# A change to a kernel

A Trainium2 kernel in Tile. Each change is traced through the code before it is run; then its result is given, and at the end why.

## The inputs

From the reference program:

~~~python
D_MODEL = 1024
BATCH = 1
SEQ = 256
DEPTH = 2
CTX_LEN = 256
GRID_W = 64
DA_HEADS = 6
DA_DIM = 32
DA_VDIM = 2 * DA_DIM
MLA_HEADS = 6
MLA_NOPE = 64
MLA_ROPE = 32
MLA_VDIM = 64
MLA_Q_RANK = 256
MLA_KV_RANK = 128
RET_HEADS = 4
RET_DIM = 64
RET_CHUNK = 128
DA_WIDTH = DA_HEADS * DA_VDIM
MLA_WIDTH = MLA_HEADS * MLA_VDIM
RET_WIDTH = RET_HEADS * RET_DIM
MIX_WIDTH = DA_WIDTH + MLA_WIDTH + RET_WIDTH
IN_SPLIT_SIZES = (DA_HEADS * 2 * DA_DIM, DA_HEADS * 2 * DA_DIM, DA_HEADS * DA_VDIM,
                  MLA_Q_RANK, MLA_KV_RANK, MLA_ROPE,
                  RET_WIDTH, RET_WIDTH, RET_WIDTH, RET_WIDTH)
IN_COLS = sum(IN_SPLIT_SIZES)
ATTN_ROT_DIM = 32
ROPE_BASE = 10000.0
Q_BLOCK = 128
N_EXPERTS = 16
N_GROUPS = 4
EXPERTS_PER_GROUP = N_EXPERTS // N_GROUPS
TOPK_GROUP = 1
TOP_K = 2
D_EXPERT = 512
ROUTED_SCALE = 1.0
N_MOD = 6
ALPHA = (2 * DEPTH) ** 0.25
BETA = (8 * DEPTH) ** -0.25
LN_EPS = 1e-5
RMS_EPS = 1e-6
~~~

The reference program's inputs, by name, type and shape:

~~~text
x: float32 [1, 256, 1024]
c: float32 [1, 1024]
ctx: float32 [1, 256, 1024]
c_ctx: float32 [1024]
w_ada: float32 [2, 1024, 6144]
b_ada: float32 [2, 6144]
w_in: float32 [2, 1024, 2592]
da_lambda: float32 [2, 4, 32]
da_subln: float32 [2, 64]
mla_q_norm: float32 [2, 256]
mla_w_uq: float32 [2, 256, 576]
mla_kv_norm: float32 [2, 128]
mla_w_ukv: float32 [2, 128, 768]
ret_decay_f: float32 [2, 4]
ret_decay_b: float32 [2, 4]
w_out: float32 [2, 1024, 1024]
ln1_g: float32 [2, 1024]
ln1_b: float32 [2, 1024]
router_w: float32 [1024, 16]
router_b: float32 [16]
exp_w1: float32 [2, 16, 1024, 512]
exp_w3: float32 [2, 16, 1024, 512]
exp_w2: float32 [2, 16, 512, 1024]
ln2_g: float32 [2, 1024]
ln2_b: float32 [2, 1024]
~~~

## The kernel

This version passes the check below. Parts that the changes do not touch are left out, as marked.

~~~python
import math
from contextlib import ExitStack
import numpy as np
import concourse.bass as bass
import concourse.tile as tile
from concourse import mybir
F32 = mybir.dt.float32
F32R = mybir.dt.float32r
BF = mybir.dt.bfloat16
I32 = mybir.dt.int32
AF = mybir.ActivationFunctionType
ALU = mybir.AluOpType
# ... lines 13 to 17 left out
LN_EPS = 1e-5
RMS_EPS = 1e-6
# ... lines 20 to 26 stand in the diff
    "q": [(0, 384)],
    "m": [(1408, 1568), (1152, 1408)],
    "kv": [(1824, 2336)],
    "qg": [(1568, 1824), (2336, 2592)],
# ... lines 31 to 69 left out
    tok = np.arange(256)
# ... lines 71 to 89 left out
    slots = np.array([s for plan in PLANS for s in sum(plan, [])])
# ... lines 91 to 93 left out
    put("beyond", np.tile(128 - caps, (128, 1)))
# ... lines 95 to 98 left out
        self.next = 0
        self.used = 0
        self.tiles = {}
        self.ring_of = {}
        self.rings = []
        self.known = len(aps)
    def add_ring(self, pool, bufs, tag, limit, halves=False, most=None):
        self.rings.append({"pool": pool, "free": bufs, "bufs": bufs, "tag": tag, "limit": limit, "halves": halves})
        self.pump(most)
    def drop_ring(self):
        r = self.rings.pop()
        assert r["free"] == r["bufs"], (r["free"], r["bufs"])
    def pump(self, most=None, after=None):
        end = min(len(self.aps), self.known) if most is None else min(len(self.aps), self.known, self.next + most)
        while self.next < end:
            n = self.next
            for r in reversed(self.rings):
                if r["free"] and n < r["limit"]:
                    break
            else:
                return
            r["free"] -= 1
            if r["halves"]:
                parts = [r["pool"].tile([128, 1024], F32R, tag=t, name=f"w{n}")[:].bitcast(F32) for t in r["tag"]]
            else:
                t = r["pool"].tile([128, 2048], F32, tag=r["tag"], name=f"w{n}", bufs=r["bufs"])
                parts = [t[:, 0:1024], t[:, 1024:2048]]
            if after is not None:
                self.nc.scalar.copy(parts[0][:, 0:1], after)
            src = self.aps[n]
            if isinstance(src, tuple):
                for p, s in zip(parts, src):
                    self.nc.sync.dma_start(p, s() if callable(s) else s)
                self.tiles[n] = parts
            else:
                self.tiles[n] = t[:, :self.widths[n]]
                self.nc.sync.dma_start(self.tiles[n], src() if callable(src) else src)
            self.ring_of[n] = r
            self.next += 1
    def take(self):
        n = self.used
        self.used += 1
        return self.tiles[n]
    def done(self, n=None):
        n = self.used - 1 if n is None else n
        self.tiles.pop(n)
        self.ring_of.pop(n)["free"] += 1
        self.pump()
# ... lines 147 to 159 left out
def build(tc, x_in, ctx_in, wada, win, wout, wexp, wqkv, rw, prm_in, bro_in, lnr, cst_in, out, dbg=None):
# ... lines 161 to 163 left out
    V, A = Engine(nc.vector, load, "V"), Engine(nc.scalar, load, "A")
    G, T, S = nc.gpsimd, nc.tensor, nc.sync
# ... lines 166 to 179 left out
        for _, w in CHUNKS:
# ... lines 181 to 215 left out
    marks = {}
# ... lines 217 to 223 left out
    marks[0] = len(aps)
# ... lines 225 to 229 left out
    marks[1] = len(aps)
    ws = Stream(nc, aps, widths)
    ws.known = marks["known", 0]
    cp = es.enter_context(tc.tile_pool(name="cp", bufs=1))
    ring = es.enter_context(tc.tile_pool(name="ring", bufs=1))
    hlp = es.enter_context(tc.tile_pool(name="hlp", bufs=4))
    ps = es.enter_context(tc.tile_pool(name="ps", bufs=2, space=PS))
# ... lines 237 to 254 left out
    ident = C("ident")
    eps_l = cp.tile([128, 1], F32, name="eps_l")
# ... lines 257 to 261 left out
    tab = cp.tile([128, 1], F32, name="tab")
# ... lines 263 to 265 left out
    def copy(out, in_, eng=None):
        if eng is None:
            n = int(np.prod(out.shape[1:]))
            eng = "A" if load["A"] + n / 1.2 + 170 < load["V"] + n / 0.96 + 70 else "V"
        if eng == "A":
            A.copy(out, in_)
        else:
            V.tensor_copy(out, in_)
    def level():
        load["A"] = load["V"] = 0.0
    def acc():
        return ps.tile([128, 512], F32, tag="acc", name="acc", bufs=2)
    def tpb():
# ... lines 279 to 290 stand in the diff
        T.matmul(o, lhsT=ll, rhs=rh, start=False, stop=stop, skip_group_check=True)
    sc32 = cp.tile([128, 8, 32], F32, name="sc32")
# ... lines 293 to 301 left out
    def scalars(pool):
        sc = pool.tile([128, 512], F32, tag="w5", name="sc", bufs=3)
        tm, t1, t2, t3, ueq = (sc[:, 24 * n:24 * n + 24] for n in range(5))
# ... lines 305 to 312 left out
        A.activation(t1, t1, AF.Exp, scale=-1.0)
        V.tensor_scalar_add(t2, t1, 1.0)
        A.activation(t3, t2, AF.Ln)
        V.tensor_scalar(ueq, t2, 1.0, None, op0=ALU.is_equal)
# ... lines 317 to 333 left out
    hsc = cp.tile([128, 2, 8, 2], F32, name="hsc")
# ... lines 335 to 338 left out
        box = {}
# ... lines 340 to 363 left out
    def gains(name, l):
        return R(name).rearrange("p (l k) -> p l k", l=2)[:, l]
# ... lines 366 to 374 left out
        tp = tpb()
# ... lines 376 to 387 left out
                V.scalar_tensor_tensor(hsc[:, 0, :, s], m[:, 1, :, s], 1.0, gains("ln2g", l - 1), op0=ALU.add,
                                       op1=ALU.mult)
                V.scalar_tensor_tensor(hsc[:, 1, :, s], m[:, 1, :, s], 1.0, gains("ln2b", l - 1), op0=ALU.add,
                                       op1=ALU.mult)
                V.tensor_add(hsc[:, 1, :, s], hsc[:, 1, :, s], m[:, 0, :, s])
    def row(dst, l, a, s):
        src = rowd[l][(a * 2 + s) * 8:(a * 2 + s) * 8 + 8, :]
        nc.scalar.dma_start(dst, bass.AP(tensor=src.tensor, offset=src.offset, ap=[[0, 128], [1, 1024]]))
    def spread(dst, src, q0, scale=1.0):
# ... lines 397 to 408 left out
    def lnrow(dst, which, l, queue=None):
        src = lnr[which, l]
        (queue or nc.scalar).dma_start(dst, bass.AP(tensor=src.tensor, offset=src.offset, ap=[[0, 128], [1, 1024]]))
    class Norm:
        def __init__(self, pool, n, bufs=2):
# ... lines 414 to 428 left out
    def rope(z, dst, cn, sn, heads, rot, pool):
        for i in range(2):
            src = z(i).rearrange("p (h d) -> p h d", d=rot)
            d = dst(i).rearrange("p (h d) -> p h d", d=rot)
            t = pool.tile([128, 512], F32, tag="w5", name="ropt", bufs=3)
            t = t[:, :heads * rot].rearrange("p (h d) -> p h d", d=rot)
            cb = C(cn)[:, rot * i:rot * i + rot].unsqueeze(1).to_broadcast([128, heads, rot])
            for o in range(2):
                sb = C(sn)[:, rot * i + o:rot * i + rot:2].unsqueeze(1).to_broadcast([128, heads, rot // 2])
                G.tensor_tensor(t[:, :, o::2], src[:, :, 1 - o::2], sb, op=ALU.mult)
            G.tensor_tensor(d, src, cb, op=ALU.mult)
            G.tensor_tensor(d, d, t, op=ALU.add)
    class Mix:
        def __init__(self, l):
            self.stack = ExitStack()
            self.pool = self.stack.enter_context(tc.tile_pool(name=f"mx{l}", bufs=1, side="right"))
        def pair(self, nm, w):
            p = self.pool
            h = p.tile([128, 8, w], F32R, tag="A", name=nm + "H")
            l1 = p.tile([128, 3, w], F32R, tag="B1", name=nm + "L1")
            l2 = p.tile([128, 5, w], F32R, tag="B2", name=nm + "L2")
            return h, [(l1, 0, 3), (l2, 3, 8)]
    def low(parts, k, n=1):
        for t, a, b in parts:
            if a <= k and k + n <= b:
                return t[:, k - a:k - a + n]
        return None
    def h_block(hH, hL, src, s, bufs_of, between=None):
        c = slice(256 * s, 256 * s + 256)
        for g in range(4):
# ... lines 459 to 465 left out
            hf = bufs_of(g)
            for kk in range(2):
                k = 2 * g + kk
                r = tp[:, 256 * kk:256 * kk + 256]
                if kk:
                    V.tensor_scalar(hf[:, kk], r, hsc[:, 0, k, s:s + 1], hsc[:, 1, k, s:s + 1], op0=ALU.mult, op1=ALU.add)
                else:
                    A.activation(hf[:, kk], r, AF.Identity, bias=hsc[:, 1, k, s:s + 1], scale=hsc[:, 0, k, s:s + 1])
            A.copy(hH[:, 2 * g:2 * g + 2, c], hf)
            for kk in range(2):
# ... lines 476 to 482 stand in the diff
        tiles = range(NT)
# ... lines 484 to 499 stand in the diff
                    o = sbig()
                    os_ = [o[:, 0:n], o[:, 512:512 + n]]
                else:
                    os_ = [acc()[:, :n] for _ in range(2)]
                box["pairs"] += 1
                for k in range(8):
                    h, lo = pieces[k // 2]
                    c = (k % 2) * w
                    for j in range(2):
# ... lines 509 to 516 stand in the diff
        project("k", 384)
# ... lines 518 to 524 stand in the diff
        V.memset(ss, 1.0)
        for i in range(4):
            junk = at.tile([128, 512], F32, name="junk", tag="w5", bufs=3)
# ... lines 528 to 534 left out
        A.activation(ss, ss, AF.Sqrt)
        for i in range(4):
            V.tensor_scalar_mul(zm[:, i, 0:128], zm[:, i, 0:128], ss[:, 0, i:i + 1])
# ... lines 538 to 546 stand in the diff
            sgm = at.tile([128, 512], F32, name="sgm", tag="w5", bufs=3)
# ... lines 548 to 553 stand in the diff
            for _ in range(n):
                if bg:
                    bg.pop(0)()
        kT = mx.tile([96, 6, 512], F32, tag="A", name="kT")
# ... lines 558 to 585 left out
                kt_ = at.tile([128, 6, 96], F32, tag="tok", name="ktok", bufs=3)
# ... lines 587 to 599 left out
                qf = at.tile([128, 6, 96], F32, tag="tok", name="qtok", bufs=3)
# ... lines 601 to 612 left out
                    r = at.tile([128, 6, 96], F32, tag="tok", name="qrtok", bufs=3)
# ... lines 614 to 632 left out
        sums = at.tile([128, NT, 16], F32, name="sums")
# ... lines 634 to 637 left out
            sq = at.tile([128, 512], F32, tag="w5", name="sq", bufs=3)
# ... lines 639 to 651 left out
            wide = at.tile([128, 512], F32, tag="w5", name="wide", bufs=3)
# ... lines 653 to 662 left out
        def scores_max(o, nkeys, scale):
# ... lines 664 to 667 left out
            P = at.tile([128, 2, 512], F32, tag="P", name="P", bufs=3)
# ... lines 669 to 674 left out
        def pv(ATs, vt, vcol, kts, dst):
            o = acc()
            for n, kt in enumerate(kts):
                for e in range(2):
# ... lines 679 to 712 stand in the diff
            nk = 512 if s == 0 else 256
            ATs = []
            for hd in range(2):
                row_ = 2 * b + hd
                AT = at.tile([128, 4, 256], F32, tag="AT", name="AT", bufs=2)
                for qt in range(2):
# ... lines 719 to 721 left out
                    for m in range(2):
                        c0 = 512 * m
# ... lines 724 to 731 left out
                    v, mxv, P = scores_max(o, nk, sc_da)
# ... lines 733 to 738 left out
                    V.scalar_tensor_tensor(P[:, 0, :nk], P[:, 1, :nk], s2, P[:, 0, :nk], op0=ALU.mult, op1=ALU.add)
                    to_keys(AT, qt, P[:, 0], nk // 128)
                    fill(per)
# ... lines 742 to 748 stand in the diff
                stack(b + 1)
            if not last:
                da(b, 1)
        while len(bg) > n_all - n_latent:
# ... lines 753 to 755 left out
        dx = hlp.tile([128, 2, 512], F32, tag="wh", name="dx")
# ... lines 757 to 766 left out
        for d_, (lp, lgx, tab, pc) in enumerate(((lpf, lgf, "cp1", "rp"), (lpb, lgb, "cm", "p"))):
# ... lines 768 to 774 left out
        for dst, src, c0 in ((rkT, zkv, 0), (rqT, zqg, 0), (gT, zqg, 256)):
# ... lines 776 to 789 left out
        jobs = [(0, 2), (0, 3), (1, 3), (1, 2), (0, 0), (1, 1)]
        for n, (d_, i) in enumerate(jobs):
            kz = at.tile([128, 4, 64], F32, tag="tok", name="kz", bufs=3)
# ... lines 793 to 801 left out
        stt = hlp.tile([128, 1024], F32, tag="wl", name="ST")
# ... lines 803 to 812 left out
        for i in tiles:
            if i % 2 == 0:
                ar = at.tile([128, 1024], F32, tag="AT", name="AR", bufs=2)
            AR.append(ar[:, 512 * (i % 2):512 * (i % 2) + 512].rearrange("p (h t) -> p h t", h=4))
            o = sbig()
            for h in range(4):
                r0 = 64 * (h % 2)
                c0 = 512 * (h % 2) + 128 * (h // 2)
# ... lines 821 to 825 left out
        for p_ in range(2):
            o = acc()
            for i in tiles:
# ... lines 829 to 835 left out
                for e in range(2):
                    T.matmul(oc[64 * e:64 * e + 64], lhsT=zkv[:, i, 256 + 128 * p_ + 64 * e:320 + 128 * p_ + 64 * e],
                             rhs=AR[i][:, 2 * e + p_], start=False, stop=True, skip_group_check=True)
            copy(mix[:, 6 + p_, :], o[:, :W])
            mean_square(6 + p_)
# ... lines 841 to 846 stand in the diff
            for e in range(2):
                h = 2 * hp + e
                o = sbig()
                for qt in range(2):
                    c0 = 512 * qt
# ... lines 852 to 859 left out
                v, mxv, P = scores_max(o, nk, sc_mla)
# ... lines 861 to 863 left out
                AT = at.tile([128, 4, 256], F32, tag="AT", name="AT", bufs=2)
# ... lines 865 to 882 left out
        while bg:
            fill(1)
        V.reciprocal(Rr[:, :, 14:16], sums[:, :, 14:16])
# ... lines 886 to 896 stand in the diff
                for k in range(4):
                    T.transpose(tp[:, 128 * k:128 * k + 128], xT[:, 4 * n + k, 128 * i:128 * i + 128], ident)
                copy(x2[:, i, 512 * n:512 * n + 512], tp)
    mixer = Mix(0)
    at_stack = ExitStack()
    at = at_stack.enter_context(tc.tile_pool(name="at0", bufs=1, side="right"))
    xs = []
    for i in range(4):
        t = at.tile([128, 1024], F32, tag="P" if i < 3 else "AT", name="xs", bufs=3 if i < 3 else 2)
# ... lines 906 to 911 left out
    hH, hL = mixer.pair("h", 512)
# ... lines 913 to 918 stand in the diff
        W = NT * 128
        tiles = range(NT)
        ns = 1 if last else 2
        if l:
# ... lines 923 to 929 stand in the diff
        def wout_half(pool, tags):
# ... lines 931 to 937 stand in the diff
        for b in by_time:
            copy(mH[:, b, :], mix[:, b, :])
            V.tensor_sub(low(mL, b)[:, 0], mix[:, b, :], mH[:, b, :].bitcast(F32))
        at_stack.close()
# ... lines 942 to 946 left out
        lnp = lns.enter_context(tc.tile_pool(name=f"lnp{l}", bufs=1))
# ... lines 948 to 954 left out
        wo = wos.enter_context(tc.tile_pool(name=f"wo{l}", bufs=4, side="right"))
# ... lines 956 to 964 left out
        tp = tpb()
# ... lines 966 to 975 left out
        rbs = ExitStack()
# ... lines 977 to 982 left out
            xT = lnp.tile([128, 8, 128], F32, tag="xT", name="xT", bufs=2)
# ... lines 984 to 1035 left out
        def small(name, shape, dt=F32):
            return rp_.tile([128] + shape, dt, name=name)
# ... lines 1038 to 1041 left out
            ab = lnp.tile([128, 2, 8], F32, name="ab")
# ... lines 1043 to 1057 left out
        lo_ = small("lo", [NT * 4, 2])
# ... lines 1059 to 1061 left out
        g2 = small("g2", [NT * 4])
# ... lines 1063 to 1066 left out
        V.tensor_tensor(g2, g2, g3, op=ALU.max)
# ... lines 1068 to 1114 left out
            V.tensor_tensor(t, t, bc("beyond"), op=ALU.mult)
# ... lines 1116 to 1124 left out
        V.tensor_tensor(s256, key.unsqueeze(1).to_broadcast(bc3), key.unsqueeze(2).to_broadcast(bc3), op=ALU.is_gt)
        V.reduce_sum(rank, s256, axis=AX.X)
# ... lines 1127 to 1135 left out
        _, regs = nc.values_load_multi_w_load_instructions(
            eidi[0:1, 0:16], engines=[mybir.EngineType.SP], min_val=0, max_val=NE - 1,
            skip_runtime_bounds_check_because="the numbers of the sixteen experts")
        slot_expert.update({(l, s): r for s, r in enumerate(regs)})
        ws.known = marks[l]
# ... lines 1141 to 1148 left out
        ex = exs.enter_context(tc.tile_pool(name=f"ex{l}", bufs=1))
# ... lines 1150 to 1158 left out
        def tiles_beyond():
            nxf = small("nxf", [1])
            V.reduce_sum(nxf, VX.rearrange("p m e -> p (m e)"), axis=AX.X)
            nxi = small("nxi", [1], I32)
            V.tensor_copy(nxi, nxf)
            return nc.values_load(nxi[0:1, 0:1], min_val=0, max_val=16 * NM,
                                  skip_runtime_bounds_check_because="at most so many tiles for each expert")
# ... lines 1166 to 1229 left out
        halves = [slice(512 * n, 512 * n + 512) for n in range(2)]
        plan = PLANS[l]
        NX = len(plan)
        Os, OTs, gms, xs_of, us, ys_of = {}, {}, {}, {}, {}, {}
        only_pe = {mybir.EngineType.PE}
# ... lines 1235 to 1256 left out
            def take(dst):
                for n, (_, p0, np_) in enumerate(plan[t]):
                    V.tensor_copy(dst[p0:p0 + np_], o[p0:p0 + np_, 2 * n:2 * n + 1])
# ... lines 1260 to 1273 left out
        def wsplit(raw):
            h = hlp.tile([128, 1024], F32R, tag="wh", name="wh")
            lo = hlp.tile([128, 1024], F32R, tag="wl", name="wl")
            A.copy(h, raw)
            c = 1024 - PF
            V.tensor_tensor(lo[:, :c], raw[:, :c], h[:, :c].bitcast(F32), op=ALU.subtract)
            G.tensor_tensor(lo[:, c:], raw[:, c:], h[:, c:].bitcast(F32), op=ALU.subtract)
            return h, lo
# ... lines 1282 to 1311 left out
        def hidden(t):
# ... lines 1313 to 1316 left out
            uH = ex.tile([128, 4, 128], F32R, tag="uH", name="uH", bufs=2)
            d = uH.rearrange("p k t -> p (k t)")
            if len(plan[t]) == 1:
                uL = ex.tile([128, 4, 128], F32R, tag="uL", name="uL", bufs=2)
                A.copy(d, tp)
                V.tensor_sub(uL.rearrange("p k t -> p (k t)"), tp, d.bitcast(F32))
                us[t] = uH, uL
# ... lines 1324 to 1333 stand in the diff
                        raw = ws.take()
                    h, lo = wsplit(raw[:, 1024 * (kk % 2):1024 * (kk % 2) + 1024])
                    mm6([(o[:, halves[n]], uH[:, kk, :], uL[:, kk, :], h[:, halves[n]], lo[:, halves[n]])
                         for n in range(2)], kk == 0, kk == 3, (0, 1, 2))
                    if kk % 2:
                        ws.done()
# ... lines 1340 to 1345 stand in the diff
                        for r0, r1, e in groups(t):
                            T.matmul(o[r0:r1, halves[n]], lhsT=u[:, kk, r0:r1], rhs=raw[e][:, halves[n]],
                                     start=(kk == 0), stop=(kk == 3), skip_group_check=True)
# ... lines 1349 to 1366 stand in the diff
        gates_of()
        cnt = small("cnt", [16])
# ... lines 1369 to 1375 left out
        def at_slots():
            by_slot(cnt, pp[:, 16 * NT:16 * NT + 16])
            for i in tiles:
                by_slot(gts[:, i, :, 0], gt[:, i])
            end = small("end", [16])
            V.tensor_tensor(end, cnt, CL("thr"), op=ALU.is_gt)
            V.tensor_tensor(end, end, CL("beyond"), op=ALU.mult)
# ... lines 1383 to 1390 stand in the diff
            for n in range(2):
                nc.scalar.dma_start(gains1[8 * n:8 * n + 8], lnr[n, l].rearrange("(k c) -> k c", c=128))
            def first_gain(which, op):
                lr = ex.tile([128, 1024], F32, name="lr")
# ... lines 1395 to 1415 left out
            def combine(j, n, dst):
                yH, yL = ys_of[j][n]
                for i in tiles:
                    oc = acc()
                    OT = OTs[j][:, 128 * i:128 * i + 128]
                    T.matmul(oc, lhsT=OT, rhs=yH, start=True, stop=False, skip_group_check=True)
                    T.matmul(oc, lhsT=OT, rhs=yL, start=False, stop=True, skip_group_check=True)
                    d = dst(i)[:, halves[n]]
                    V.tensor_add(d, d, oc)
            def combines(j):
                return [lambda n=n: combine(j, n, lambda i: f[:, i]) for n in range(2)]
# ... lines 1427 to 1437 left out
            with tc.manual_schedule(engines=only_pe):
# ... lines 1439 to 1461 left out
                for n in range(2):
                    combine(NX - 1, n, lambda i: x1[:, i])
            rows2 = ring2.tile([128, 2048], F32, tag="w", name="rows2", bufs=RB[l][1])
            g2r, b2r = rows2[:, 0:1024], rows2[:, 1024:2048]
            lnrow(g2r, 2, l, S)
# ... lines 1467 to 1473 stand in the diff
                for i in tiles:
                    T.transpose(gp[:, 128 * i:128 * i + 128], O[i], ident)
# ... lines 1476 to 1480 left out
                xo = ex.tile([128, 8, 128], F32, name="xo", tag="x", bufs=2)
                pick(xo, O)
                yy = sbig()
                beyond_products((xo[:, 0:4], xo[:, 4:8]), ei, yy, from_ring)
                for n in range(2):
                    yo = ex.tile([128, 512], F32, tag="yH", name="yo", bufs=2)
# ... lines 1487 to 1502 left out
        else:
            tmpi = small("tmpi", [1])
            NXG = 3
# ... lines 1506 to 1546 left out
                        t = tile2("uL", "t")[:, 0]
# ... lines 1548 to 1552 left out
            def combine(t, k, share=False):
                c = slice(128 * (k % 4), 128 * (k % 4) + 128)
                oc = acc()
                for n, y in enumerate(ys_of[t][k // 4]):
                    T.matmul(oc, lhsT=y[:, c], rhs=OTs[t], start=(n == 0), stop=(n == 1), skip_group_check=True)
# ... lines 1558 to 1565 stand in the diff
            with tc.manual_schedule(engines=only_pe):
                for t in range(2):
                    ones_at(t)
                    lists(t)
# ... lines 1570 to 1576 stand in the diff
                tokens(0)
                for t in range(NX):
                    steps = combines(t - 2) if t > 1 else [[] for _ in range(4)]
# ... lines 1580 to 1586 left out
                    more = [[], [lambda t=t: lists(t + NXG)], [], [lambda t=t: to_tokens(t + NXG)]]
                    if t + NXG >= NX:
                        more = [[]] * 4
                    if t:
                        down(t - 1, more)
                    else:
# ... lines 1593 to 1599 stand in the diff
                    V.tensor_scalar(O[i], C("iota"), pj[:, i:i + 1], None, op0=ALU.is_equal)
                ll = acc()
# ... lines 1602 to 1605 left out
                ot = rp_.tile([128, W], F32R, tag="OT", name="ot", bufs=NXG + 3)[:].bitcast(F32)
                transposed_ones(ot, O)
# ... lines 1608 to 1620 stand in the diff
                x = xT[:, s, k]
                T.matmul(means[s], lhsT=mean_of.to_broadcast([128, 128]), rhs=x, start=(k == 0), stop=(k == 7),
                         skip_group_check=True)
                if k == 0:
                    sums[s] = ex.tile([128, 256], F32, name=f"sums{s}")
                sq = tile2("uH", "sq")[:, 0] if k else sums[s]
# ... lines 1627 to 1692 stand in the diff
_IN = ["x_in", "ctx_in", "wada", "win", "wout", "wexp", "wqkv", "rw", "prm", "bro", "lnr", "cst"]
def layout(i):
# ... lines 1695 to 1700 left out
    parts = []
# ... lines 1702 to 1730 left out
def kernel(**inputs):
# ... lines 1732 to 1735 left out
    args = [nc.dram_tensor(f"in_{n}_dram", arrays[n].shape, F32, kind="ExternalInput").ap() for n in _IN]
    args.append(nc.dram_tensor("out_0_dram", (256, 1024), F32, kind="ExternalOutput").ap())
# ... lines 1738 to 1741 left out
~~~

## The check

Each version is built for the chip and then run in the instruction-level simulator with its race detector on. The run must end, and the outputs must be finite and agree with the reference within bounds. A version can fail by a data race, a semaphore race, a deadlock, NaN or inf, wrong values, a read of memory that it has not written, or a refusal by the build. The simulator fills memory that was never written with NaN and refuses most reads of bytes that still belong to an earlier tile. Tile gives a tile its slot at its first write; tiles of one tag take their slots in the order in which the code first writes them, while other ready work may be reordered; a deadlock over slots is found when the kernel is built.

## Change 1, to the kernel above

~~~diff
--- before.py
+++ after.py
@@ -20,7 +20,7 @@
 LAM_INIT = [0.8 - 0.6 * math.exp(-0.3 * l) for l in range(DEPTH)]
 NE = 16
 BIG = 8192.0
-CHUNKS = [("q", 384), ("k", 384), ("v", 384), ("m", 416), ("kv", 512), ("qg", 512)]
+CHUNKS = [("q", 384), ("k", 384), ("v", 384), ("m", 416), ("qg", 512), ("kv", 512)]
 CHUNK_COLS = {
     "k": [(384, 768)],
     "v": [(768, 1152)],
@@ -279,12 +279,23 @@
         return ps.tile([128, 512], F32, tag="tp", name="tp", bufs=2)
     def sbig():
         return ps.tile([128, 1024], F32, tag="s", name="s", bufs=2)
-    def split(raw, n, pool=None, tags=("wh", "wl"), sub=None):
-        h = (pool or hlp).tile([128, 1024], F32R, tag=tags[0], name=tags[0])
-        lo = (pool or hlp).tile([128, 1024], F32R, tag=tags[1], name=tags[1])
-        A.copy(h[:, :n], raw)
+    def split(raw, n, pool=None, tags=("wh", "wl"), sub=None, high=None, into=None):
+        h, lo = into() if into else ((pool or hlp).tile([128, 1024], F32R, tag=t, name=t) for t in tags)
+        if high is None:
+            A.copy(h[:, :n], raw)
+        else:
+            high.tensor_copy(h[:, :n], raw)
         (sub or V).tensor_tensor(lo[:, :n], raw, h[:, :n].bitcast(F32), op=ALU.subtract)
         return h[:, :n], lo[:, :n]
+    def split_win(w, sub=(None, None), into=None):
+        pieces = []
+        for half in range(2):
+            raw = ws.take()
+            for q in range(2):
+                pieces.append(split(raw[:, 2 * q * w:2 * q * w + 2 * w], 2 * w, sub=sub[half],
+                                    into=(into or {}).get(2 * half + q)))
+            ws.done()
+        return pieces
     def mm3(o, lh, ll, rh, rl, start, stop):
         T.matmul(o, lhsT=lh, rhs=rh, start=start, stop=False, skip_group_check=True)
         T.matmul(o, lhsT=lh, rhs=rl, start=False, stop=False, skip_group_check=True)
@@ -476,7 +487,7 @@
                 k = 2 * g + kk
                 (G if kk else V).tensor_tensor(low(hL, k)[:, 0, c], hf[:, kk], hH[:, k, c].bitcast(F32),
                                                op=ALU.subtract)
-    def attention(l, mx, at, hH, hL, mix):
+    def attention(l, mx, at, hH, hL, mix, ready=()):
         last = l == DEPTH - 1
         NT = 2 if last else 4
         W = NT * 128
@@ -484,16 +495,15 @@
         level()
         z = {}
         box = {"pairs": 0}
-        def project(name, w):
+        def project(name, w, into=None, between=None):
             nt = NT if name in ("q", "qg") else 4
             t = at.tile([128, nt, w], F32, name="z" + name, tag="z" + name)
             z[name] = t
-            pieces = []
-            for half in range(2):
-                raw = ws.take()
-                for q in range(2):
-                    pieces.append(split(raw[:, 2 * q * w:2 * q * w + 2 * w], 2 * w, sub=G if l and name == "q" and half else V))
-                ws.done()
+            pieces = list(ready) if name == "q" else []
+            if not pieces:
+                pieces = split_win(w, into=into)
+            if between is not None:
+                box["between"] = between()
             for p_ in range(nt // 2):
                 n = 160 if name == "m" and last and p_ else w
                 if box["pairs"] % 2:
@@ -509,8 +519,47 @@
                         i = 2 * p_ + j
                         mm3(os_[j], hH[:, k, 128 * i:128 * i + 128], low(hL, k)[:, 0, 128 * i:128 * i + 128],
                             h[:, c:c + n], lo[:, c:c + n], k == 0, k == 7)
+                    if between is not None:
+                        next(box["between"], None)
                 for j in range(2):
                     copy(t[:, 2 * p_ + j, :n], os_[j])
+        stacks = {}
+        def stack_steps(b):
+            if b not in stacks:
+                KK = [hlp.tile([128, 2, 512], F32R, tag="wh", name="KK") for _ in range(2)]
+                QF = [hlp.tile([128, 2, 512], F32R, tag="wl", name="QF") for _ in range(2)]
+                QR = at.tile([128, 4, 256], F32R, tag="QR", name="QR", bufs=1)
+                stacks[b] = (KK, QF, [QR[:, 0:2], QR[:, 2:4]])
+            KK, QF, QR = stacks[b]
+            jobs = [(KK, 128 * i, z["k"][:, i], False) for i in range(2)]
+            for i in range(2):
+                jobs += [(QF, 128 * i, z["q"][:, i], True), (KK, 256 + 128 * i, z["k"][:, 2 + i], False)]
+            if not last:
+                jobs += [(QF, 256 + 128 * i, z["q"][:, 2 + i], True) for i in range(2)]
+            jobs += [(QR, 128 * i, qrot[:, i], True) for i in range(2)]
+            parts = {}
+            def prepare(n):
+                dst, c0, src, isq = jobs[n]
+                s4 = parts[n] = at.tile([128, 4, 4, 32], F32R, tag="tok", name="s4", bufs=3)
+                sv = src[:, 128 * b:128 * b + 128].rearrange("p (h d) -> p h d", d=32)
+                sv = sv.unsqueeze(2).to_broadcast([128, 4, 2, 32])
+                hi_, lo_ = (s4[:, :, 0::2], s4[:, :, 1::2]) if isq else (s4[:, :, 0:2], s4[:, :, 2:4])
+                A.copy(hi_, sv)
+                (G if n % 3 else V).tensor_tensor(lo_, sv, hi_.bitcast(F32), op=ALU.subtract)
+            def turn(n):
+                dst, c0, src, isq = jobs[n]
+                s4 = parts.pop(n)
+                tp = tpb()
+                for h in range(4):
+                    T.transpose(tp[:, 128 * h:128 * h + 128], s4[:, h].rearrange("p r d -> p (r d)").bitcast(F32), ident)
+                t2 = tp.rearrange("p (g h t) -> p g h t", g=2, t=128)
+                for g in range(2):
+                    copy(dst[g][:, :, c0:c0 + 128], t2[:, g])
+            return [lambda n=n: prepare(n) for n in range(len(jobs))], [lambda n=n: turn(n) for n in range(len(jobs))]
+        def stack(b):
+            for prepare, turn in zip(*(rest.pop(b, None) or stack_steps(b))):
+                prepare()
+                turn()
         qrot = at.tile([128, 2, 384], F32, name="qrot")
         project("q", 384)
         rope(lambda i: z["q"][:, i], lambda i: qrot[:, i], "C2d", "S2d", 12, 32, at)
@@ -518,7 +567,7 @@
         rope(lambda i: z["k"][:, i], lambda i: z["k"][:, i], "C2d", "S2d", 12, 32, at)
         project("v", 384)
         if last:
-            second_norm(0)
+            second_norm(0, at)
         project("m", 416)
         zm = z["m"]
         ss = at.tile([128, 2, 4], F32, name="ss")
@@ -538,9 +587,6 @@
             if i in tiles:
                 V.tensor_scalar_mul(zm[:, i, 160:416], zm[:, i, 160:416], ss[:, 1, i:i + 1])
         rope(lambda i: zm[:, i, 128:160], lambda i: zm[:, i, 128:160], "C2d", "S2d", 1, 32, at)
-        project("kv", 512)
-        zkv = z["kv"]
-        rope(lambda i: zkv[:, i, 0:256], lambda i: zkv[:, i, 0:256], "C2r", "S2r", 4, 64, at)
         project("qg", 512)
         zqg = z["qg"]
         for i in tiles:
@@ -548,6 +594,39 @@
             A.activation(sgm[:, :256], zqg[:, i, 256:512], AF.Sigmoid)
             V.tensor_mul(zqg[:, i, 256:512], zqg[:, i, 256:512], sgm[:, :256])
         rope(lambda i: zqg[:, i, 0:256], lambda i: zqg[:, i, 0:256], "C2r", "S2r", 4, 64, at)
+        spare = [mix[:, 2 * n:2 * n + 2].rearrange("p a t -> p (a t)").bitcast(F32R) for n in range(4)] if not last else [
+            mix[:, 4 * n:4 * n + 4].rearrange("p a t -> p (a t)").bitcast(F32R) for n in range(2)]
+        def in_at(*tags):
+            return lambda: [at.tile([128, 1024], F32R, tag=t, name="w" + t, bufs=3 if t == "P" else 2) for t in tags]
+        def in_mix(n):
+            return lambda: spare[n:n + 2]
+        into = {2: in_at("P", "P"), 3: in_at("P", "AT")}
+        into.update({1: in_mix(0)} if last else {0: in_mix(0), 1: in_mix(2)})
+        def first_stacks():
+            prepare, turn = stack_steps(0)
+            n0 = len(turn)
+            more = stack_steps(1)
+            prepare += more[0][:-2]
+            turn += more[1][:-2]
+            rest[1] = more[0][-2:], more[1][-2:]
+            for _ in range(2):
+                prepare.pop(0)()
+            yield
+            while turn:
+                for _ in range(per_step):
+                    if prepare:
+                        prepare.pop(0)()
+                    if turn:
+                        turn.pop(0)()
+                yield
+        rest = {}
+        per_step = 2 if last else 1
+        with tc.manual_schedule(engines={mybir.EngineType.PE}):
+            project("kv", 512, into, first_stacks)
+            for _ in box["between"]:
+                pass
+        zkv = z["kv"]
+        rope(lambda i: zkv[:, i, 0:256], lambda i: zkv[:, i, 0:256], "C2r", "S2r", 4, 64, at)
         level()
         bg = []
         def fill(n):
@@ -679,34 +758,6 @@
                     T.matmul(o[64 * e:64 * e + 64, :256], lhsT=vt[:, kt, vcol + 64 * e:vcol + 64 * e + 64],
                              rhs=ATs[e][:, n, :], start=(n == 0), stop=(n == len(kts) - 1), skip_group_check=True)
             copy(dst, o[:, :256])
-        stacks = {}
-        def stack(b):
-            if b not in stacks:
-                KK = [hlp.tile([128, 2, 512], F32R, tag="wh", name="KK") for _ in range(2)]
-                QF = [hlp.tile([128, 2, 512], F32R, tag="wl", name="QF") for _ in range(2)]
-                QR = at.tile([128, 4, 256], F32R, tag="QR", name="QR", bufs=1)
-                stacks[b] = (KK, QF, [QR[:, 0:2], QR[:, 2:4]])
-            KK, QF, QR = stacks[b]
-            jobs = []
-            for i in range(2):
-                jobs += [(QR, 128 * i, qrot[:, i], True), (KK, 128 * i, z["k"][:, i], False)]
-            for i in range(2):
-                jobs += [(QF, 128 * i, z["q"][:, i], True), (KK, 256 + 128 * i, z["k"][:, 2 + i], False)]
-            if not last:
-                jobs += [(QF, 256 + 128 * i, z["q"][:, 2 + i], True) for i in range(2)]
-            for n, (dst, c0, src, isq) in enumerate(jobs):
-                s4 = at.tile([128, 4, 4, 32], F32R, tag="tok", name="s4", bufs=3)
-                sv = src[:, 128 * b:128 * b + 128].rearrange("p (h d) -> p h d", d=32)
-                sv = sv.unsqueeze(2).to_broadcast([128, 4, 2, 32])
-                hi_, lo_ = (s4[:, :, 0::2], s4[:, :, 1::2]) if isq else (s4[:, :, 0:2], s4[:, :, 2:4])
-                A.copy(hi_, sv)
-                (G if n % 2 else V).tensor_tensor(lo_, sv, hi_.bitcast(F32), op=ALU.subtract)
-                tp = tpb()
-                for h in range(4):
-                    T.transpose(tp[:, 128 * h:128 * h + 128], s4[:, h].rearrange("p r d -> p (r d)").bitcast(F32), ident)
-                t2 = tp.rearrange("p (g h t) -> p g h t", g=2, t=128)
-                for g in range(2):
-                    copy(dst[g][:, :, c0:c0 + 128], t2[:, g])
         sc_da = 32 ** -0.5
         def da(b, s):
             KK, QF, QR = stacks[b]
@@ -742,7 +793,6 @@
                 ATs.append(AT)
             pv(ATs, z["v"], 128 * b, range(4) if s == 0 else (2, 3), mix[:, b, 256 * s:256 * s + 256])
         per = 1
-        stack(0)
         for b in range(3):
             da(b, 0)
             if b < 2:
@@ -841,6 +891,7 @@
             G.tensor_tensor(mix[:, 6 + p_, :], mix[:, 6 + p_, :], gT[:, p_, :], op=ALU.mult)
             fill(1)
         sc_mla = 96 ** -0.5
+        level()
         def mla(hp, s):
             nk = 512 if s == 0 else 256
             ATs = []
@@ -886,11 +937,13 @@
         rescale(5)
         dump(f"mix{l}", mix)
     x1t = {}
-    def second_norm(l):
+    def second_norm(l, pool):
         xT, x2 = x1t["T"][:, 0], x1t["t"]
+        g = pool.tile([128, 512], F32, tag="w5", name="g2", bufs=3)
+        for n, name in enumerate(("ln2g", "ln2b")):
+            V.tensor_copy(g[:, 8 * n:8 * n + 8], gains(name, l))
         for k in range(8):
-            V.tensor_scalar(xT[:, k], xT[:, k], gains("ln2g", l)[:, k:k + 1], gains("ln2b", l)[:, k:k + 1], op0=ALU.mult,
-                            op1=ALU.add)
+            V.tensor_scalar(xT[:, k], xT[:, k], g[:, k:k + 1], g[:, 8 + k:9 + k], op0=ALU.mult, op1=ALU.add)
         for i in range(2):
             for n in range(2):
                 tp = tpb()
@@ -913,6 +966,7 @@
     for s in range(2):
         h_block(hH, hL, xs[2 * s:2 * s + 2], s,
                 lambda g: at.tile([128, 2, 256], F32, tag="w5", name="hf", bufs=3))
+    ready = ()
     for l in range(DEPTH):
         last = l == DEPTH - 1
         NT = 2 if last else 4
@@ -923,7 +977,7 @@
             at_stack = ExitStack()
             at = at_stack.enter_context(tc.tile_pool(name=f"at{l}", bufs=1, side="right"))
         mix = at.tile([128, 8, W], F32, name="mix")
-        attention(l, mixer.pool, at, hH, hL, mix)
+        attention(l, mixer.pool, at, hH, hL, mix, ready)
         level()
         mH, mL = mixer.pair("m", W)
         pieces = []
@@ -931,7 +985,7 @@
             for half in range(2):
                 raw = ws.take()
                 for q in range(2):
-                    pieces.append(split(raw[:, 1024 * q:1024 * q + 1024], 1024, pool, tags))
+                    pieces.append(split(raw[:, 1024 * q:1024 * q + 1024], 1024, pool, tags, V if pool else G, high=None if pool else G))
                 ws.done()
         wout_half(None, ("wh", "wl"))
         by_time = (0, 1, 2, 6, 7, 3, 4, 5)
@@ -1324,10 +1378,35 @@
             else:
                 copy(d.bitcast(F32), tp)
                 us[t] = uH[:].bitcast(F32)
-        def down(t, between=((),) * 4, final=None):
-            o = sbig()
+        def down(t, between=((),) * 4, final=None, pieces=None):
             u = us.pop(t)
+            ys_of[t] = []
+            def parts_of(src, n):
+                yH = ex.tile([128, 512], F32R, tag="yH", name="yH", bufs=2)
+                yL = ex.tile([128, 512], F32R, tag="yL", name="yL", bufs=2)
+                if final is not None:
+                    ym = ex.tile([128, 512], F32, tag="u", name="ym", bufs=2)
+                    V.tensor_mul(ym, src, final[:, halves[n]])
+                    src = ym
+                A.copy(yH, src)
+                V.tensor_sub(yL, src, yH.bitcast(F32))
+                ys_of[t].append((yH, yL))
+            if pieces is not None:
+                uH, uL = u
+                for n in range(2):
+                    o = sbig()[:, 0:512]
+                    for kk in range(4):
+                        h, lo = pieces[kk]
+                        for j, (lh, r) in enumerate(((uH, h), (uH, lo), (uL, h))):
+                            T.matmul(o, lhsT=lh[:, kk, :], rhs=r[:, halves[n]], start=(kk == 0 and j == 0),
+                                     stop=(kk == 3 and j == 2), skip_group_check=True)
+                        if kk % 2:
+                            for s in between[2 * n + kk // 2]:
+                                s()
+                    parts_of(o, n)
+                return
             if len(plan[t]) == 1:
+                o = sbig()
                 uH, uL = u
                 for kk in range(4):
                     if kk % 2 == 0:
@@ -1340,6 +1419,7 @@
                     for s in between[kk]:
                         s()
             else:
+                o = sbig()
                 for kk in range(4):
                     raw = ws.take()
                     for n in range(2):
@@ -1349,18 +1429,8 @@
                     ws.done()
                     for s in between[kk]:
                         s()
-            ys_of[t] = []
             for n in range(2):
-                yH = ex.tile([128, 512], F32R, tag="yH", name="yH", bufs=2)
-                yL = ex.tile([128, 512], F32R, tag="yL", name="yL", bufs=2)
-                src = o[:, halves[n]]
-                if final is not None:
-                    ym = ex.tile([128, 512], F32, tag="u", name="ym", bufs=2)
-                    V.tensor_mul(ym, src, final[:, halves[n]])
-                    src = ym
-                A.copy(yH, src)
-                V.tensor_sub(yL, src, yH.bitcast(F32))
-                ys_of[t].append((yH, yL))
+                parts_of(o[:, halves[n]], n)
         def from_ring():
             t = ringb.tile([128, 2048], F32, tag="w", name="wo", bufs=RB[l][0])
             return t[:, 0:1024], t[:, 1024:2048]
@@ -1383,8 +1453,9 @@
             V.tensor_tensor(end, end, cnt, op=ALU.add)
             for m in range(NM):
                 V.tensor_scalar(VX[:, m, :], end, 128.0 * (m + 1), None, op0=ALU.is_gt)
+            return tiles_beyond()
         if last:
-            at_slots()
+            beyond = at_slots()
             f = x1t["f"]
             G.memset(f, 0.0)
             gains1 = ex.tile([16, 128], F32, name="gains1")
@@ -1467,7 +1538,7 @@
             lnrow(b2r, 3, l, S)
             for _ in range(3):
                 ws.drop_ring()
-            with tc.For_i(0, tiles_beyond(), 1):
+            with tc.For_i(0, beyond, 1):
                 ei, pj, gj = next_beyond()
                 gp = acc()
                 O = [ones_beyond(i, pj) for i in tiles]
@@ -1558,8 +1629,6 @@
                 add_to_stream(k, oc, share)
             def tile2(tag, name):
                 return ex.tile([128, 2, 256], F32, tag=tag, name=name, bufs=2)
-            def from_hlp():
-                return [hlp.tile([128, 1024], F32R, tag=t, name="wo")[:].bitcast(F32) for t in ("wh", "wl")]
             def combines(t):
                 return [[lambda k=k: combine(t, k) for k in (2 * q, 2 * q + 1)] for q in range(4)]
             level()
@@ -1570,7 +1639,7 @@
                 ws.pump(after=gms[1])
                 for t in range(2):
                     to_tokens(t)
-                at_slots()
+                beyond = at_slots()
                 ones_at(2)
                 lists(2)
                 to_tokens(2)
@@ -1593,7 +1662,14 @@
                         for x in sum(more, []):
                             x()
                 hidden(NX - 1)
-            with tc.For_i(0, tiles_beyond(), 1):
+                pieces = []
+                for c in range(2):
+                    raw = ws.take()
+                    pieces += [wsplit(raw[:, 1024 * q:1024 * q + 1024]) for q in range(2)]
+                    ws.done()
+            for _ in range(2):
+                ws.drop_ring()
+            with tc.For_i(0, beyond, 1):
                 ei, pj, gj = next_beyond()
                 O = [rp_.tile([128, 128], F32, tag="O", name="O", bufs=2 * NT) for _ in tiles]
                 for i in tiles:
@@ -1608,13 +1684,16 @@
                 xo = ex.tile([128, 8, 128], F32R, tag="xH", name="xo")[:].bitcast(F32)
                 place(xo, xg[0])
                 yy = sbig()
-                beyond_products((xo[:, 0:4], xo[:, 4:8]), ei, yy, from_hlp)
+                beyond_products((xo[:, 0:4], xo[:, 4:8]), ei, yy, from_ring)
                 yo = ex.tile([128, 8, 128], F32R, tag="xL", name="yo")[:].bitcast(F32)
                 V.tensor_scalar_mul(yo, yy.rearrange("p (k c) -> p k c", c=128), gpl)
                 for k in range(8):
                     oc = acc()
                     T.matmul(oc, lhsT=yo[:, k], rhs=ot, start=True, stop=True)
                     add_to_stream(k, oc)
+            ws.rings[0]["limit"] = 10 ** 9
+            ws.known = marks["known", 1]
+            ws.pump()
             means = [tpb()[:, 0:256] for _ in range(2)]
             sums = {}
             def stats_of(s, k):
@@ -1627,66 +1706,83 @@
                 A.activation(sq, x, AF.Square)
                 if k:
                     (G if s else V).tensor_tensor(sums[s], sums[s], sq, op=ALU.add)
-            with tc.manual_schedule(engines=only_pe):
-                down(NX - 1, combines(NX - 2))
-                for k in range(8):
-                    combine(NX - 1, k, True)
-                    if k:
-                        stats_of(0, k - 1)
-                stats_of(0, 7)
-                for k in range(8):
-                    stats_of(1, k)
-            for _ in range(2):
-                ws.drop_ring()
-            ws.rings[0]["limit"] = 10 ** 9
-            ws.known = marks["known", 1]
-            ws.pump()
-            A.activation(tab, sums[0][:, 0:1], AF.Sqrt, bias=eps_l, scale=0.0)
-            stats = []
-            st = sbig()
-            for s in range(2):
-                row_ = small(f"mean{s}", [256])
+            abs_, stats, norm = {}, {}, {}
+            def by_token(s):
+                row_ = ex.tile([128, 256], F32, name=f"mean{s}")
                 A.copy(row_[0:1], means[s][0:1])
-                o = st[:, 512 * s:512 * s + 4]
+                norm[s] = sbig()
+                o = norm[s][:, 0:4]
                 for i in range(2):
                     c = slice(128 * i, 128 * i + 128)
                     T.matmul(o[:, i:i + 1], lhsT=row_[0:1, c], rhs=one[0:1], start=True, stop=True, skip_group_check=True)
                     T.matmul(o[:, 2 + i:3 + i], lhsT=sums[s][:, c], rhs=mean_of, start=True, stop=True, skip_group_check=True)
-                mv = small(f"mv{s}", [4])
-                ab_ = small(f"ab{s}", [2, 2])
+                mv = ex.tile([128, 4], F32, name=f"mv{s}")
+                ab_ = abs_[s] = ex.tile([128, 2, 2], F32, name=f"ab{s}")
                 V.tensor_copy(mv, o)
                 V.tensor_tensor(ab_[:, 0], mv[:, 0:2], mv[:, 0:2], op=ALU.mult)
                 V.scalar_tensor_tensor(ab_[:, 0], mv[:, 2:4], LN_EPS, ab_[:, 0], op0=ALU.add, op1=ALU.subtract)
                 V.reciprocal(ab_[:, 0], ab_[:, 0])
                 A.activation(ab_[:, 0], ab_[:, 0], AF.Sqrt)
                 V.scalar_tensor_tensor(ab_[:, 1], mv[:, 0:2], -1.0, ab_[:, 0], op0=ALU.mult, op1=ALU.mult)
-                tp = acc()
+            def on_partitions(s):
+                tp = norm[s] = norm[s][:, 512:1024]
                 for a in range(2):
                     for i in range(2):
                         c = 256 * a + 128 * i
-                        T.matmul(tp[:, c:c + 128], lhsT=ab_[:, a, i:i + 1].to_broadcast([128, 128]), rhs=ident,
+                        T.matmul(tp[:, c:c + 128], lhsT=abs_[s][:, a, i:i + 1].to_broadcast([128, 128]), rhs=ident,
                                  start=True, stop=True, skip_group_check=True)
-                r = tile2("yH", "r")
-                A.copy(r.rearrange("p a t -> p (a t)"), tp)
-                stats.append(r)
-            rbs.close()
-            mixer = Mix(l + 1)
-            hH, hL = mixer.pair("h", 512)
-            for s in range(2):
-                c = slice(256 * s, 256 * s + 256)
-                for g in range(4):
-                    x = xT[:, s, 2 * g:2 * g + 2]
+                stats[s] = tile2("yH", "r")
+                A.copy(stats[s].rearrange("p a t -> p (a t)"), tp)
+            with tc.manual_schedule(engines={mybir.EngineType.DVE, mybir.EngineType.PE}):
+                down(NX - 1, combines(NX - 2), pieces=pieces)
+                for k in range(8):
+                    combine(NX - 1, k, True)
+                    if k:
+                        stats_of(0, k - 1)
+                stats_of(0, 7)
+                for k in range(2):
+                    stats_of(1, k)
+                A.activation(tab, sums[0][:, 0:1], AF.Sqrt, bias=eps_l, scale=0.0)
+            ready = split_win(CHUNKS[0][1], (G, None))
+            with tc.manual_schedule(engines={mybir.EngineType.DVE, mybir.EngineType.PE, mybir.EngineType.Activation}):
+                by_token(0)
+                for k in range(2, 6):
+                    stats_of(1, k)
+                on_partitions(0)
+                for k in range(6, 8):
+                    stats_of(1, k)
+            with tc.manual_schedule(engines={mybir.EngineType.DVE, mybir.EngineType.Activation}):
+                rbs.close()
+                mixer = Mix(l + 1)
+                hH, hL = mixer.pair("h", 512)
+                hfs = {}
+                def normalise(n, s, k0, k1):
+                    x = xT[:, s, k0:k1]
+                    sh = [128, k1 - k0, 256]
+                    src = norm[s].rearrange("p (a t) -> p a t", a=2) if (n, s) == (0, 0) else stats[s]
                     for a, op in ((0, ALU.mult), (1, ALU.add)):
-                        (G if g % 2 and a else V).tensor_tensor(x, x, stats[s][:, a:a + 1].to_broadcast([128, 2, 256]), op=op)
-                    hf = tile2(("u", "uH", "uL")[g % 3], "hf")
-                    for kk in range(2):
-                        k = 2 * g + kk
-                        A.activation(hf[:, kk], x[:, kk], AF.Identity, bias=hsc[:, 1, k, s:s + 1], scale=hsc[:, 0, k, s:s + 1])
-                    A.copy(hH[:, 2 * g:2 * g + 2, c], hf)
-                    for kk in range(2):
-                        k = 2 * g + kk
-                        (G if kk else V).tensor_tensor(low(hL, k)[:, 0, c], hf[:, kk], hH[:, k, c].bitcast(F32),
-                                                       op=ALU.subtract)
+                        (G if n > 1 and n % 2 and a else V).tensor_tensor(x, x, src[:, a:a + 1].to_broadcast(sh), op=op)
+                def modulate(n, s, k0, k1):
+                    hf = hfs[n] = tile2(("u", "uH", "uL")[n % 3], "hf")
+                    for k in range(k0, k1):
+                        A.activation(hf[:, k - k0], xT[:, s, k], AF.Identity, bias=hsc[:, 1, k, s:s + 1],
+                                     scale=hsc[:, 0, k, s:s + 1])
+                    A.copy(hH[:, k0:k1, 256 * s:256 * s + 256], hf[:, 0:k1 - k0])
+                def lower(n, s, k0, k1):
+                    for k in range(k0, k1):
+                        (G if k % 2 else V).tensor_tensor(low(hL, k)[:, 0, 256 * s:256 * s + 256], hfs[n][:, k - k0],
+                                                          hH[:, k, 256 * s:256 * s + 256].bitcast(F32), op=ALU.subtract)
+                jobs = [(0, 0, 1), (0, 1, 2)] + [(s, k, k + 2) for s in range(2) for k in range(0, 8, 2) if s or k]
+                normalise(0, *jobs[0])
+                for n, j in enumerate(jobs):
+                    modulate(n, *j)
+                    if n + 1 < len(jobs):
+                        normalise(n + 1, *jobs[n + 1])
+                    lower(n, *j)
+                    if n == 0:
+                        by_token(1)
+                    if n == 1:
+                        on_partitions(1)
         exs.close()
         hps.close()
     es.close()
~~~

### Trace

1. Hunks in the diff's order.
 - `CHUNKS`: "qg" moves in front of "kv".
 - `split` gains `high` and `into`. The new `split_win` takes two ring tiles and makes four (h, lo) pairs, by default in `hlp` tags "wh" and "wl".
 - `attention` and `project`: `ready`, `into` and `between` arguments. `between` is a generator stepped once per k.
 - `stack_steps`: stack building is cut into `prepare` (tag "tok", 3 slots) and `turn` (PSUM tag "tp", 2 slots; writes `hlp` tiles KK/QF and `at` tile QR).
 - `second_norm(0, at)`: gains are copied into a "w5" tile.
 - "kv" is projected after "qg", inside `manual_schedule` on PE, with weights in `mix`, "P", "AT" and `hlp`, and with the stacks interleaved.
 - The old `stack` and `stack(0)` go; an extra `level()` is added before `mla`.
 - `wout_half` splits partly on GpSimd.
 - `down` gains `pieces`, with one `sbig` per half; `parts_of` is factored out.
 - `at_slots` returns `tiles_beyond()`.
 - Layer 0: final weights are split before the loop, rings are dropped earlier, and `from_hlp` becomes `from_ring`.
 - Layer 0 tail: statistics, normalisation and `ready` are re-ordered.

2. CHUNKS order. Does the stream deliver the right chunk? The calls run q, k, v, m, qg, kv, and the stream is filled by `for _, w in CHUNKS:`. Both orders now agree. "qg" and "kv" both have width 512.

3. `split` and `ready`. `list(ready) if name == "q" else []` gives an empty list in layer 0, so `split_win(w, into=into)` runs. In layer 1 the four pairs come from `split_win(CHUNKS[0][1], (G, None))`, with w = 384 and each 768 columns wide. `h[:, c:c + n]` reaches 768. `high.tensor_copy` on G reads and writes SBUF only, so the rule in the Trainium skill's PSUM page that GpSimd cannot touch PSUM is not at stake.

4. `down(NX - 1, ..., pieces=pieces)`. Can yH run out of its two slots? `between[2 * n + kk // 2]` runs combines k = 0..3 of tile NX-2 before `parts_of(o, 0)`, and k = 4..7 before `parts_of(o, 1)`. `ys_of[t][k // 4]` thus frees entry 0 before the first new yH and entry 1 before the second. It closes.

5. Layer 0 loop. The four `wsplit` pairs fill all four "wh" and four "wl" slots across the loop. `beyond_products(..., from_ring)` no longer needs `hlp`, so no slot is missing there. The lines that create `ringb` are left out.

6. Tail statistics. `means` holds both "tp" slots. `down`, `combine`, `by_token` and `on_partitions` use `sbig` and `acc` only. `norm[0]` and `norm[1]` are the two "s" slots. `o` lies in columns 0:4 and the second use in 512:1024, one bank each. mean, mv and ab moved to `ex`, so `rbs.close()` before `by_token(1)` does no harm. The growth in `ex` is about 2 KiB; its total cannot be formed from the printed lines.

7. `second_norm`. `g[:, 0:16]` is written by two copies before the scalar reads `g[:, k:k + 1]` and `g[:, 8 + k:9 + k]`. It closes.

8. Destinations of the kv pieces. In layer 0, `{0: in_mix(0), 1: in_mix(2)}` uses spare[0..3], each 2 × 512 = 1024 columns, and pieces 2 and 3 use three P and one AT. No kv piece is in `hlp`. In the last layer W = 256, so spare has two entries of 4 × 256 = 1024 columns, and `{1: in_mix(0)}` covers piece 1 only. Key 0 is absent, so piece 0 gets `into=None`: one "wh" and one "wl" slot of `hlp`.

9. Count of `hlp` slots during kv; the pool has `bufs=4`. Each stack makes two KK ("wh") and two QF ("wl") tiles, 4 KiB per partition each, the size of a weight piece.
 - Layer 0: 2 + 2 = 4. It fits once the qg pieces are free, and PE has read those before kv.
 - Last layer: piece 0 (1) + stack 0 (2) + stack 1 (2) = 5 of 4 for "wh", and likewise for "wl".
 Stack 0 is read by `da(0, ...)` only after the projection, so the fifth tile can only take piece 0's slot.

10. When is piece 0 free? "kv" has nt = 4, so p_ = 0, 1. Piece 0 is `pieces[k // 2]` for k = 0, 1, and is read last at p_ = 1, k = 1. That is step 10 of the 16 k steps, and generator call 10 follows it.

11. When is the fifth tile first written? In the last layer a stack has 2 + 4 + 2 = 8 jobs: KK, KK, QF, KK, QF, KK, QR, QR. The turn list holds 8 + 6 = 14. Call 1 runs two prepares and yields. With `per_step = 2 if last else 1`, call 2 does turns 1 and 2, call 3 turns 3 and 4, call 4 turns 5 and 6, and call 5 turns 7 and 8. Call 6, after p_ = 0, k = 5, does turns 9 and 10; call 7, after k = 6, does turns 11 and 12.
 Turn 9 is stack 1's first KK job. `copy(dst[g][:, :, c0:c0 + 128], t2[:, g])` for g = 0 takes the fourth "wh" slot; for g = 1 it needs a fifth. Piece 0 is still owed the PE reads of step 9 (p_ = 1, k = 0) and step 10.

12. Does PE get past the wait? The copy for g = 1 runs on ACT or DVE and does not itself block PE. It does keep turn 9's `tp` alive. Turn 10 (KK, i = 1) takes the other "tp" slot, and its g = 1 copy targets the same KK tile without a slot. Turn 11 (QF) calls `tpb()`: both "tp" slots are held. Its transposes cannot start until turn 9's copy for g = 1 has read `tp`.
 The block is under `tc.manual_schedule(engines={mybir.EngineType.PE})`, so PE keeps the code's order, and the matmuls of p_ = 0, k = 7 and p_ = 1, k = 0, 1 stand behind turn 11.

13. Is another release possible? P, AT and mix do not serve tag "wh". The stack 0 tiles wait for `da`, which follows. The qg pieces are already counted as free. The cycle is: transpose of turn 11 waits for a "tp" slot; that waits for the copy into KK[1] of stack 1; that waits for a "wh" slot; that waits for the matmul at p_ = 1, k = 1; that stands behind turn 11 on PE. At one turn per call, turn 9 would fall in call 10, just after piece 0's last read; at two it falls four calls earlier.

14. Remaining places. QR has one slot; stack 1's two QR jobs are held back in `rest[1]`, and `stack(b + 1)` runs them later. "tok" holds at most three s4 tiles, as prepares run two ahead. Both close.

15. Weighing. The last-layer kv projection asks for five "wh" tiles of four while PE order puts the freeing matmul behind a transpose starved of "tp". It does not depend on timing, given that the manual schedule keeps PE's code order. No race or wrong read precedes it in the printed lines. The forecast is a deadlock over slots, found while the kernel is built.

Verdict before the run: it deadlocks (chance of passing: 9 in 100).

### Result

The version deadlocked.

~~~text
DeadlockException: Deadlock detected!
Tile w160_8196 (needed by I-8197, InstDMACopy from kernel.py::135) is waiting for a slot of tag 'w' of pool 'ring' (bufs=3); all of that tag's slots are held by w157_7522, w158_7600, w159_7610.
Tile KK_7626 (needed by I-7755, InstTensorCopy from kernel.py::158) is waiting for a slot of tag 'wh' of pool 'hlp' (bufs=4); all of that tag's slots are held by KK_7620, KK_7621, KK_7625, wh_7594.
Tile s4_7782 (needed by I-7783, InstTensorCopy from kernel.py::158) is waiting for a slot of tag 'tok' of pool 'at1' (bufs=3); all of that tag's slots are held by s4_7746, s4_7756, s4_7772.
Tile tp_7775 (needed by I-7776, InstMatmult from kernel.py::554) is waiting for a slot of tag 'tp' (without tag= or offset=, a tile's tag is its name) of pool 'ps' (bufs=2); all of that tag's slots are held by tp_7749, tp_7759.
If the tiles on a line above must be live at the same time, raise bufs= for their tag or give some of them another tag.
  line 1834, in kernel: with tile.TileContext(nc, schedule_with_timeline_sim=True) as tc:
~~~

## Trying a fix

Steps 9 to 13 already found this fault. `KK_7626` is stack 1's second key tile; its four `wh` slots are held by three KK tiles and piece 0, `wh_7594`. `tp_7775` is starved behind it. A repair must delay that tile until piece 0's last read, which one turn per call does.

~~~diff
--- before.py
+++ after.py
@@ -621,5 +621,5 @@
                 yield
         rest = {}
-        per_step = 2 if last else 1
+        per_step = 1
         with tc.manual_schedule(engines={mybir.EngineType.PE}):
             project("kv", 512, into, first_stacks)
~~~

Turn 9 now falls in call 10, behind piece 0's last matmul on PE, so the fifth `wh` tile gets its slot; the fifth `wl` tile comes later still. The 14 turns end at call 15 of 16, and two slots of `tp` and three of `tok` suffice. One call is left over. The larger risk is a fault in layer 1 or in its left-out lines that the deadlock hid, or a race or wrong value, since nothing has been simulated yet. Chance of passing: 77 in 100.

The patched version was refused by the build.

~~~text
DOES NOT COMPILE: [INTERNAL_ERROR] [NCC_INLA001] Unhandled exception with message: === BIR verification failed ===
Reason: Instruction output is consumed by FP32r matmult I-1024 but is not rounded to FP32r
Instruction: I-1501
Opcode: TensorCopy
Instruction Source: (TensorCopy: I-1501)Source Kernel "kernel:"File "kernel.py",line 158
Output index: 0
Argument AP:
Access Pattern: [[4096,128],[1,256]]
Offset: 0
Memory Location: {mix_304}@SB<0,115424>(128x16384)#Internal DebugInfo: <mix_304||[128, 8, 512]>
[cut]
~~~

### A second try, on top of the first

The deadlock is gone, so the first cause held; the build now shows a fault that it hid. The verifier names `mix_304`, [128, 8, 512] in layer 0. FP32r matmult I-1024 reads that tensor, while TensorCopy I-1501 writes 256 float32 columns there unrounded. Change 1 makes `spare` from `mix[...]` with `.bitcast(F32R)`; the kv matmuls read these views. Later `pv` ends in `copy(dst, o[:, :256])` into `mix` as F32. The order is harmless, but the verifier evidently joins the two uses through the one tensor. A repair must give the weights their own F32R tensor in the same bytes, as tags "P" and "AT" already do. Rounding `mix` itself would cost the mixer's low part. The last layer's `spare` repeats the slip; other printed FP32r operands are F32R tiles.

~~~diff
--- before.py
+++ after.py
@@ -595,6 +595,6 @@
             V.tensor_mul(zqg[:, i, 256:512], zqg[:, i, 256:512], sgm[:, :256])
         rope(lambda i: zqg[:, i, 0:256], lambda i: zqg[:, i, 0:256], "C2r", "S2r", 4, 64, at)
-        spare = [mix[:, 2 * n:2 * n + 2].rearrange("p a t -> p (a t)").bitcast(F32R) for n in range(4)] if not last else [
-            mix[:, 4 * n:4 * n + 4].rearrange("p a t -> p (a t)").bitcast(F32R) for n in range(2)]
+        room = at.tile([128, W // 128, 1024], F32R, tag="mix", name="wmix", bufs=1)
+        spare = [room[:, n] for n in range(W // 128)]
         def in_at(*tags):
             return lambda: [at.tile([128, 1024], F32R, tag=t, name="w" + t, bufs=3 if t == "P" else 2) for t in tags]
@@ -977,5 +977,5 @@
             at_stack = ExitStack()
             at = at_stack.enter_context(tc.tile_pool(name=f"at{l}", bufs=1, side="right"))
-        mix = at.tile([128, 8, W], F32, name="mix")
+        mix = at.tile([128, 8, W], F32, tag="mix", name="mix", bufs=1)
         attention(l, mixer.pool, at, hH, hL, mix, ready)
         level()
~~~

Both tiles take 8 * W columns, so the one slot of tag `mix` keeps its size: four entries of 1024 columns at W = 512, two at W = 256. The printed code first writes `mix` in `da`, behind the kv projection, so it can wait for the weights' last read without a cycle. An earlier write of `mix` in a left-out line, ahead of the first write of `room`, would deadlock. Another verifier refusal behind the cut message, or a race in the reordered tail, weighs more. Chance of passing: 77 in 100.

The patched version passed the check.

The pass confirms the slot schedule and the separate F32R tensor; the patched version was not run on a chip. The first patch breaks the cycle. The second keeps the weights in the same bytes and changes no value that the kernel computes: the order of uses was harmless before, so it meets the verifier's rule rather than removing an error that a chip would have met. The patches give up the last layer's two turns per call, and the first write of `mix` now waits for all weights in `room`. Each layer had its own printed slip in `spare`; no run tested them apart. The first try says a repair "must delay that tile"; another buffer for piece 0 would also break the cycle. The second try says a repair must put the F32R tensor "in the same bytes"; an F32R tensor in other bytes, where there is room, would satisfy the verifier too.

## Why change 1 failed

Two rules decide the case. The first is in the check's message: a tile waits until a slot of its tag is free. Under `manual_schedule` that wait becomes a cycle when the matmuls that would free the slot stand behind a PE instruction that depends on it. Before the change, `stack(0)` ran after the kv projection, so no projection weight waited behind it on PE.

The second rule is in the build's refusal: the output of an instruction that an FP32r matmul consumes has to be rounded to FP32r. The refusal shows it applied without regard to order, since the write it names comes after the matmul has its weights. The patched version reuses the same bytes through a second tensor and passes, so the rule follows the tensor and not the bytes; whether it compares columns within one tensor is not shown. A bitcast view of `mix` therefore puts the later F32 results under the rule for weights. Two tiles that share a tag with one slot share bytes but stay two tensors. Before the change, no projection weight lay in `mix`.

On a chip. The build stops while the instructions are being ordered, so no program exists and nothing reaches a chip.

The trace in hindsight. The forecast was right. Steps 9 to 13 decided it, and the recount agrees: 1 + 2 + 2 = 5 tiles for four slots, turns 9 and 10 in call 6, piece 0 last read at step 10 of 16. The result bears out the assumption of step 15 that PE keeps the code's order. The "tok" line is an effect of the cycle, and the ring's line likely is too. Step 5 rested on the left-out creation of `ringb`.

Step 8 decided where the kv weights go by counting columns. It did not ask whether a bitcast view of an F32 tile may feed an FP32r matmul, and the deadlock hid that second fault until the first try. At one turn per call, turn 9 falls in call 10 of the patched version, which passed with five tiles still sharing four slots.

To carry over. When slot-taking work is interleaved into a projection whose engine order is fixed, find the turn whose tile exceeds the tag's slots and check that the last read of the tile it replaces does not stand behind work that the wait starves. Repeat this for each layer's own step rate and buffer placement. When a buffer is borrowed for FP32r operands, give them their own tile of that dtype, under the same tag where the bytes are to be shared, and not a bitcast view of a tile that also takes unrounded F32 results.
